# Two conditioned blocks: convolution, state-space scan, two attention kinds and feed-forwards

A Trainium2 kernel in raw Bass, and a series of changes to it. Each change is traced through the code, then its result is given.

Every engine's program walks the same list of matmul steps from `plan()`, two column blocks per step. SP streams the weights into three rotating `raw` buffers, and the PE multiplies into `acc` banks and M0 to M2, while M3 and M4 serve norms, scan scores, scan outputs and attention. ACT evaluates activations, squares and inverse roots; the DVE drains products into a four-slot ring `fr`; Pool forms low parts and scan products. Named counting semaphores order the engines. On the PE, `take(bank)` waits for the count that the bank's last user recorded in `free`.

## The inputs

The reference program's inputs, by name, type and shape:

~~~text
x: float32 [1, 256, 1024]
c: float32 [1, 1024]
w_ada: float32 [1, 1024, 6144]
b_ada: float32 [1, 6144]
ln1: float32 [1, 1024]
ln2: float32 [1, 1024]
w_in: float32 [1, 1024, 11296]
conv_w: float32 [1, 3, 1024]
ssm_conv_w: float32 [1, 4, 4096]
ssm_conv_b: float32 [1, 4096]
dt_bias: float32 [1, 32]
a_log: float32 [1, 32]
d_skip: float32 [1, 32]
ssm_norm_w: float32 [1, 2048]
w_conv_out: float32 [1, 1024, 1024]
w_ssm_out: float32 [1, 2048, 1024]
w_o: float32 [1, 1024, 1024]
w_up: float32 [1, 1024, 4096]
w_down: float32 [1, 4096, 1024]
final_norm: float32 [1024]
c_2: float32 [1, 1024]
ln1_g_2: float32 [1, 1024]
ln2_g_2: float32 [1, 1024]
w_ada_2: float32 [1, 1024, 6144]
b_ada_2: float32 [1, 6144]
w_in_2: float32 [1, 1024, 3080]
b_f_2: float32 [1, 8]
fox_qk_g_2: float32 [1, 2, 64]
diff_qk_g_2: float32 [1, 2, 64]
diff_lam_2: float32 [1, 4, 64]
diff_norm_g_2: float32 [1, 128]
w_out_2: float32 [1, 1024, 1024]
w_gate_2: float32 [1, 1024, 2816]
w_up_2: float32 [1, 1024, 2816]
w_down_2: float32 [1, 2816, 1024]
~~~

## The kernel

This version passes the check below. Parts that the changes do not touch are left out, as marked.

~~~python
from contextlib import ExitStack
import numpy as np
import concourse.bass as bass
from concourse import mybir
F32 = mybir.dt.float32
F32R = mybir.dt.float32r
I32 = mybir.dt.int32
ALU = mybir.AluOpType
ACT = mybir.ActivationFunctionType
AX_X = mybir.AxisListType.X
P = 128
T = 256
TT = T // P
D = 1024
KB = D // P
CW = 256
NB = CW // P
DSSM = 2 * D
HEADS = 32
GROUPS = 8
HD = 64
DFF1 = 4 * D
DFF2 = 2816
EPS = 1e-6
NEG = -1.0e30
LAM_INIT = 0.2
NRAW, NHL, NACC, NF = 3, 3, 3, 4
STAGGER = 448
C2_GAP = 4
NA0 = 2 * D // CW
U1, YC, YS, MG, U2, HID, U3, MX, U4, HID2 = 0, 8, 16, 32, 40, 48, 80, 88, 96, 104
class Step:
    def __init__(self, kind, j, part, kts, cols, act, kt0=0, k=0, nk=1):
        self.kind, self.j, self.part, self.kts, self.cols = kind, j, part, kts, cols
        self.act, self.kt0, self.k, self.nk = act, kt0, k, nk
        self.tokens_out = kind in ("dt", "fv", "dv", "fg")
        self.last = k == nk - 1
        self.g = None
        self.group = 1
        self.banks = None
        self.full = kts * cols == KB * CW
        self.tile = None
def plan():
    steps = []
    def add(kind, j, w, r0, rows, c0, cols, act, kt0=0, k=0, nk=1):
        steps.append(Step(kind, j, (w, r0, rows, c0, cols), rows // P, cols, act, kt0, k, nk))
    w_in = "w_in"
    GL, CB, CC, CX, Z, XBC = 0, 2 * D, 3 * D, 4 * D, 5 * D, 5 * D + DSSM
    DT = XBC + DSSM + 2 * GROUPS * P
# ... lines 50 to 128 left out
N_VEC = 3 * HEADS + 8 + 4 * HD
def param_rows(w):
# ... lines 131 to 141 left out
    for name in ("fox_qk_g_2", "diff_qk_g_2"):
        v = w[name][0]
        rows[1, at:at + 2, 0:HD] = v
        rows[1, at:at + 2, HD:P] = v
        at += 2
    rows[1, at:at + 1] = w["diff_norm_g_2"]
    rows[2] = w["ssm_conv_w"].reshape(P, P)
    cols = rows.transpose(2, 0, 1).reshape(P, 3 * P)
    vec = np.concatenate([w[name].reshape(-1) for name in ("dt_bias", "a_log", "d_skip", "b_f_2", "diff_lam_2")])
    return np.concatenate([cols, np.broadcast_to(vec, (P, N_VEC))], axis=1)
def build(nc, a, out):
    steps = plan()
    NS = len(steps)
    first = {}
    for n, s in enumerate(steps):
        first.setdefault((s.kind, s.j, s.k), n)
    start_of = {}
    for n, s in enumerate(steps):
        start_of.setdefault(s.kind, n)
    QK_ORDER = [(s.kind, s.j) for s in steps if s.kind in ("dq", "dk", "fq", "fk")]
    X0, C0, Z0, I0 = (start_of[k] for k in ("xbc", "cc", "z", "dq"))
    SCAN0 = C0 + 1
    SOFT_AT = X0 + 3
    NCOL = 12 * KB - NB * NA0
# ... lines 166 to 171 left out
    def col_ready(c):
        return col_step[c - NB * NA0 - 1] + 2
# ... lines 174 to 178 left out
    LO_NB = 1
# ... lines 180 to 186 left out
    with ExitStack() as ctx, ExitStack() as programs:
        def sb(name, shape, dt=F32, stack=ctx):
            return stack.enter_context(nc.sbuf_tensor(name, shape, dt))
        sems = {}
        class Sems:
            def __call__(self, name):
                if name not in sems:
                    sems[name] = ctx.enter_context(nc.semaphore(name))
                return sems[name]
        S = Sems()
# ... lines 197 to 217 left out
        hidl = sb("hidl", [P, 32, T], F32R, arena)
        arena.close()
        arena = ExitStack()
        qk = sb("qk", [P, 16, T], F32, arena)
        v = sb("v", [P, TT, D], F32, arena)
        mxh = sb("mxh", [P, KB, T], F32R, arena)
        mxl = sb("mxl", [P, KB, T], F32R, arena)
        arena.close()
        arena = ExitStack()
        ada_w = sb("ada_w", [P, NA0, NB, D], F32, arena)
        arena.close()
        sb("arena", [P, 18, D])
        xT = sb("xT", [P, KB, T])
        par_all = sb("par_all", [P, 3 * P + N_VEC])
        par = par_all[:, 0:3 * P].rearrange("p (a b) -> p a b", b=P)
        cact = sb("cact", [P, D])
        mod = sb("mod", [P, 96])
        gain = sb("gain", [P, 5, KB])
        small = sb("small", [P, 16])
        ident = sb("ident", [P, P])
        ones = sb("ones", [P, P])
        blk64 = sb("blk64", [P, P])
        tri = sb("tri", [P, T])
        mask_st = sb("mask_st", [P, P])
        mask_r = sb("mask_r", [P, P], F32R)
# ... lines 243 to 257 left out
        DIAG = [diag_a[:, 0, :], diag_a[:, 1, :], diag_b[:, 0, :], diag_b[:, 1, :]]
        arena = ExitStack()
        cum_t = sb("cum_t", [P, 3 * P], F32R, arena)
        arena.close()
        maps = sb("maps", [P, 3 * 2 * 3 * P])
        seg, ex, sc = (maps[:, i * 6 * P:(i + 1) * 6 * P].rearrange("p (a b) -> p a b", b=3 * P) for i in range(3))
        colw = sb("colw", [P, 2, D])
        nmx = sb("nmx", [P, 2, 2])
        qs = sb("qs", [P, 8])
        qr = sb("qr", [P, 8])
        qt = sb("qt", [P, 8])
        rs = sb("rs", [P, 4, 2])
        rr = sb("rr", [P, 4, 2])
        EX = [ex[:, 0, :], ex[:, 1, :]] + [t_[:, :, :].rearrange("p a b -> p (a b)")[:, 0:3 * P] for t_ in (gt, cct)]
        EXS = [ex[:, 0, :], ex[:, 1, :]] + [t_[:, :, :].rearrange("p a b -> p (a b)")[:, 0:3 * P] for t_ in (diag_a, rt)]
        dtr = cct[:, :, :].rearrange("p a b -> p (a b)")[:, 0:6 * TT * HEADS]\
            .rearrange("p (a b) -> p a b", b=TT * HEADS)
        dt_sb = sb("dt_sb", [P, TT, HEADS])
        dta = sb("dta", [P, TT, 2 * HEADS])
        nac = sb("nac", [P, TT, HEADS])
        hb = par_all[:, 3 * P:3 * P + 3 * HEADS].rearrange("p (a b) -> p a b", b=HEADS)
        nega = sb("nega", [P, HEADS])
        dsk = sb("dsk", [P, HEADS // 2])
        bf = par_all[:, 3 * P + 3 * HEADS:3 * P + 3 * HEADS + 8]
        lamw = par_all[:, 3 * P + 3 * HEADS + 8:3 * P + N_VEC].rearrange("p (a b) -> p a b", b=HD)
        nlf = sb("nlf", [P, TT, 8])
        fcum = sb("fcum", [P, TT, 8])
        acc = [ctx.enter_context(nc.psum_tensor(f"acc{i}", [P, 512], F32)) for i in range(NACC)]
        M0, M1, M2, M3, M4 = (ctx.enter_context(nc.psum_tensor(f"m{i}", [P, 512], F32)) for i in range(5))
        Z_BANK = [(M1, "M1"), (M2, "M2"), (M3, "M3"), (M0, "M0")]
        BANK = {f"acc{i}": b for i, b in enumerate(acc)} | {"M0": M0, "M1": M1, "M2": M2}
        ln_cols, ada_b = par[:, 0, 0:16], par[:, 0, 16:112]
        conv_w, norm_w, final_w = par[:, 1, 0:24], par[:, 1, 24:40], par[:, 1, 40:48]
        ln2_cols, ssm_b, qk_gain, dn_gain = par[:, 1, 48:64], par[:, 1, 64:96], par[:, 1, 96:100], par[:, 1, 100:101]
        ssm_w = par[:, 2, :]
        SH = [mod[:, 0:8], mod[:, 24:32], None, mod[:, 48:56], mod[:, 72:80]]
        SCL = [mod[:, 8:16], mod[:, 32:40], None, mod[:, 56:64], mod[:, 80:88]]
        GATE = [mod[:, 16:24], mod[:, 40:48], mod[:, 64:72], mod[:, 88:96]]
        LN = [ln_cols[:, 0:8], ln_cols[:, 8:16], None, ln2_cols[:, 0:8], ln2_cols[:, 8:16]]
        NORM_U = [U1, U2, None, U3, U4]
        NEG_LAM = small[:, 0:1]
# ... lines 299 to 310 left out
        def raw_of(n):
            return raw[:, n % NRAW, 0:steps[n].kts, 0:steps[n].cols]
        def wait_raw(eng, n):
            eng.wait_ge(S(f"raw_in{n % NRAW}"), 16 * (n // NRAW + 1))
        N_CONST = 28
        def drained(s, nb):
            i = NB * s.j + nb
            if s.kind in ("dq", "dk", "fq", "fk"):
                return "qk_raw", NB * QK_ORDER.index((s.kind, s.j)) + nb + 1
            return {
                "dt": ("dt_z", nb + 1), "fg": ("fg_z", nb + 1), "xbc": ("conv_done", i + 1), "cc": ("cc_out", i + 1),
                "cx": ("cx_in", i + 1), "cb": ("f_ready", YC + i + 1), "gc": ("gate", i + 1), "gs": ("gate", 9 + i),
                "co": ("gate_used", i + 1), "so": ("gate_used", 9 + i), "z": ("sz_done", i + 1),
                "wo": ("x_ready", i + 1), "dn": ("x_ready", KB + i + 1), "o2": ("x_ready", 3 * KB + i + 1),
                "d2": ("x_ready", 4 * KB + i + 1), "up": ("f_ready", HID + i + 1), "gt": ("silu_g", i + 1),
                "u2": ("f_ready", HID2 + i + 1), "dv": ("v_out", i + 1), "fv": ("v_out", 5 + i),
            }[s.kind]
        ROOT = {0: 1, 1: 2, 2: 3, 4: 5}
        SUMS = {0: KB, 1: KB + 1, 2: KB + 2, 4: KB + 3}
        def square_at(n, b, x=0):
            return {0: 0, 1: KB, 2: 2 * KB, 4: 4 * KB}[n] + (2 * b + x if n == 2 else b)
        def added_at(n, b, x=0):
            return {1: 0, 2: KB - 2, 4: 3 * (KB - 2)}[n] + (2 * (b - 1) + x if n == 2 else b - 1)
# ... lines 334 to 346 left out
        def split_late(n):
            return I0 <= n < start_of["o2"]
        def z_blocks(zs):
            return range(NB * (zs - 5), NB * (zs - 4)) if 5 <= zs < 13 else ()
        unfinished = [0]
# ... lines 352 to 360 left out
        def _(sp):
            sp.dma_start(cact[:, :], a["c_rows"][0:1, :].to_broadcast([P, D])).then_inc(S("c_in"), 16)
            sp.dma_start(par_all[:, :], a["params"]).then_inc(S("par_in"), 16)
            for item in stream:
                kind, n = item
                if kind == "col":
                    if n == C2COL:
                        sp.wait_ge(S("col_sum"), n)
                        sp.dma_start(cact[:, :], a["c_rows"][1:2, :].to_broadcast([P, D])).then_inc(S("c2_in"), 16)
                    if n >= 2:
                        sp.wait_ge(S("col_sum"), n - 1)
# ... lines 372 to 382 left out
                src = a["tiles"][s.tile] if s.full else a[f"rest{s.tile}"]
                sp.dma_start(raw_of(n), src.rearrange("p (k c) -> p k c", c=s.cols)).then_inc(S(f"raw_in{n % NRAW}"), 16)
            for b in range(KB):
                sp.wait_ge(S("x_ready"), 4 * KB + b + 1)
# ... lines 387 to 389 left out
        def _(pool):
            pool.memset(ident[:, :], 0.0).then_inc(S("pc"), 1)
            pool.memset(ones[:, :], 1.0).then_inc(S("pc"), 1)
            pool.memset(blk64[:, :], 0.0).then_inc(S("pc"), 1)
            pool.memset(tri[:, :], 1.0).then_inc(S("pc"), 1)
            pool.memset(mask_st[:, :], 0.0).then_inc(S("pc"), 1)
            pool.memset(mask_ts[:, :], 0.0).then_inc(S("pc"), 1)
# ... lines 397 to 421 left out
            pool.tensor_copy(mask_r[:, :], mask_st[:, :]).then_inc(S("pc"), 1)
            pool.tensor_copy(ident_r[:, :], ident[:, :]).then_inc(S("pc"), 1)
            pool.memset(eps_ones[:, :], EPS).then_inc(S("pc"), 1)
            pool.wait_ge(S("pc"), 24)
            none = ident[2 * HEADS:P, 0:1]
            pool.tensor_copy(pick[2 * HEADS:P, :], none.to_broadcast([P - 2 * HEADS, HEADS])).then_inc(S("pc"), 1)
            pool.wait_ge(S("pc"), 25)
            pool.tensor_copy(cum_t[2 * HEADS:P, :], none.to_broadcast([P - 2 * HEADS, 3 * P])).then_inc(S("pc"), 1)
            for i, o in enumerate((0, HEADS)):
                pool.wait_ge(S("pc"), 26 + i)
                pool.tensor_copy(pick[o:o + HEADS, :], ident[o:o + HEADS, o:o + HEADS]).then_inc(S("pc"), 1)
            pool.wait_ge(S("pc"), N_CONST)
            def add_squares(n, b):
                for x in range(2 if n == 2 else 1):
# ... lines 436 to 441 left out
                    else:
                        first = rt[:, x, :]
                        pool.wait_ge(S("sq_added"), added_at(n, b - 1, x) + 1)
                    pool.tensor_tensor(rt[:, x, :], first, sq[:, k % 4, :], ALU.add).then_inc(S("sq_added"), 1)
            def lo_part(i):
                hi, lo = dest(i)
                pool.wait_ge(S("act_hi"), i + 1)
                pool.tensor_tensor(lo, fr[:, i % NF, :], hi.bitcast(F32), ALU.subtract).then_inc(S("act_lo"), 1)
            def attn_tick(m):
                w = m - 1
                if w < 16:
                    pool.wait_ge(S("rr_ready"), w + 1)
                    if w >= 4:
                        pool.wait_ge(S("tr_done"), product_with(w - 4) + 1)
                    for t in range(TT):
                        ins = pool.tensor_scalar(DIAG[w % 4][:, t * P:(t + 1) * P], ident[:, :], rr[:, w % 4, t:t + 1],
                                                 None, ALU.mult)
                    ins.then_inc(S("diag_done"), 1)
                c = product_of(m - 5)
                if c is not None and c >= 4 and c % 2:
                    lo_part(MX + 4 + (c - 4) // 2)
                c = product_of(m - 6)
                if c is not None and c < 4:
                    lo_part(MX + c)
            for i in range(U1, YC):
                lo_part(i)
            for n in range(NS):
                s = steps[n]
                for nb in range(NB):
                    if (n, nb) in tick_at and tick_at[n, nb]:
                        attn_tick(tick_at[n, nb])
                    if s.kind == "cb":
                        lo_part(YC + NB * s.j + nb)
                    q = NB * (n - SCAN0) + nb
                    if 0 <= q < HEADS:
                        pool.wait_ge(S("exp_done"), q + 1)
                        pool.wait_ge(S("sc_done"), q // 4 + 1)
                        pool.tensor_tensor(EXS[q % 4], EXS[q % 4], sc[:, q // 4 % 2, :], ALU.mult).then_inc(S("mul_done"), 1)
                zs = n - Z0
                if 1 <= zs < 9:
                    k = 2 * (zs % 2)
                    pool.wait_ge(S("zsq"), NB * zs)
                    pool.tensor_tensor(sq[:, k, :], sq[:, k, :], sq[:, k + 1, :], ALU.add).then_inc(S("zpair"), 1)
                if 0 <= zs < 8:
                    for nb in range(NB):
                        b = NB * zs + nb
                        pool.wait_ge(S("sz_done"), b + 1)
                        pool.wait_ge(S("yadd_done"), b + 1)
                        pool.tensor_tensor(xs[:, b, :], xs[:, b, :], gt[:, nb, :], ALU.mult).then_inc(S("yz_done"), 1)
                for b in z_blocks(zs):
                    lo_part(YS + b)
                if s.kind == "so" and s.last:
                    for nb in range(NB):
# ... lines 495 to 519 left out
        def _(act):
# ... lines 521 to 527 left out
            def hi_part(i, shift=None):
                hi, _ = dest(i)
                x = fr[:, i % NF, :]
                act.wait_ge(S("f_ready"), i + 1)
                if shift is None:
                    act.activation(hi, x, ACT.Copy).then_inc(S("act_hi"), 1)
# ... lines 534 to 551 left out
            def log_exp_table():
                act.preload_act_table_set("natural_log_exp_and_others")
            def inverse_root(dst, sums, n, done):
                link(act.activation(dst, sums, ACT.Ln, bias=eps[:, 0:1], scale=1.0 / n))
                act.activation(dst, dst, ACT.Exp, scale=-0.5).then_inc(S(done), 1)
# ... lines 557 to 570 left out
            def link(ins):
                chain[0] += 1
                ins.then_inc(S("act_chain"), 1)
                act.wait_ge(S("act_chain"), chain[0])
# ... lines 575 to 599 left out
            def attn_tick(m):
                if m < 16:
                    b, e = m % 2, EX[m % 4]
                    act.wait_ge(S("mx_done"), m + 1)
                    if m >= 4:
                        act.wait_ge(S("tr_done"), product_with(m - 4) + 1)
                    act.activation(e[:, 0:P], seg[:, b, 0:P], ACT.Exp, bias=nmx[:, b, 0:1],
                                   accum_out=rs[:, m % 4, 0:1])
                    act.activation(e[:, P:3 * P], seg[:, b, P:3 * P], ACT.Exp, bias=nmx[:, b, 1:2],
                                   accum_out=rs[:, m % 4, 1:2]).then_inc(S("ex_done"), 1)
                c = product_of(m - 2)
                if c is not None:
                    act.wait_ge(S("tr_done"), c + 1)
                    if c >= 2:
                        act.wait_ge(S("pv_done"), c - 1)
                    act.activation(sc[:, c % 2, :], M3[:, 0:3 * P], ACT.Copy).then_inc(S("pt_done"), 1)
                c = product_of(m - 4)
                if c is not None and c < 4:
                    act.wait_ge(S("o_copied"), c + 1)
                    act.activation(sq[:, 0, :], cv[:, c % 2, :], ACT.Square).then_inc(S("osq"), 1)
                c = product_of(m - 5)
                if c is not None and c < 4:
                    act.wait_ge(S("osum"), c + 1)
                    if c:
                        act.wait_ge(S("f_ready"), MX + c)
                    inverse_root(sq[:, 1, :], M0[:, 0:T], P, "oroot")
                if c is not None and c >= 4 and c % 2:
                    hi_part(MX + 4 + (c - 4) // 2)
                c = product_of(m - 6)
                if c is not None and c < 4:
                    hi_part(MX + c)
            jq = 0
            pending = []
            for n in range(NS):
# ... lines 634 to 641 left out
                zs = n - Z0
                if 1 <= zs < 9:
                    for nb in range(NB):
                        act.wait_ge(S("yz_done"), NB * (zs - 1) + nb + 1)
                        if zs >= 3:
                            act.wait_ge(S("zsum_done"), zs - 2)
                        act.activation(sq[:, 2 * (zs % 2) + nb, :], xs[:, NB * (zs - 1) + nb, :],
                                       ACT.Square).then_inc(S("zsq"), 1)
                if zs in (5, 9):
                    log_exp_table()
                    act.wait_ge(S("zsum_done"), zs - 1)
                    for bank, _ in Z_BANK[0:2] if zs == 5 else Z_BANK[2:4]:
                        inverse_root(bank[:, :], bank[:, :], 2 * P, "zroot")
                for nb in range(NB):
                    bank = BANK[s.banks[nb]]
                    ps, free = bank[:, 0:T], S(drained(s, nb)[0])
                    takes = s.last and s.kind in ("xbc", "cc", "gc", "z", "gs", "up", "dq", "dk", "fq", "fk", "fv",
                                                  "dv", "gt")
                    if takes:
                        act.wait_ge(S("acc_ready"), s.g + nb + 1)
                    elif pending:
                        hi_part(pending.pop())
# ... lines 664 to 688 left out
                    if s.kind == "up":
                        i = NB * s.j + nb
                        if i >= 2:
                            act.wait_ge(S("f_ready"), HID + i - 1)
                        act.activation(gt[:, nb, :], ps, ACT.Relu).then_inc(S("relu"), 1)
                    if s.kind == "gt":
                        i = NB * s.j + nb
                        if i >= 2:
                            act.wait_ge(S("f_ready"), HID2 + i - 1)
                        act.activation(gt[:, nb, :], ps, ACT.Silu).then_inc(free, 1)
                    if s.kind in ("dq", "dk", "fq", "fk"):
                        b = {"dq": 0, "dk": 4, "fq": 8, "fk": 12}[s.kind] + NB * s.j + nb
                        if nb == 0 and QK_ORDER.index((s.kind, s.j)):
                            act.wait_ge(S("qsum_done"), QK_ORDER.index((s.kind, s.j)))
                        act.activation(sq[:, 2 + nb, :], ps, ACT.Square).then_inc(S("qsq"), 1)
                        act.activation(qk[:, b, :], ps, ACT.Copy).then_inc(free, 1)
                    if s.kind in ("fv", "dv"):
# ... lines 706 to 708 left out
                    if nb == 0 and prev in ("dq", "dk", "fq", "fk"):
                        jq += 1
                        act.wait_ge(S("qsum_done"), jq)
                        if jq > 1:
                            act.wait_ge(S("qbc_done"), jq - 1)
                        act.activation(qs[:, :], M0[:, 0:8], ACT.Copy).then_inc(S("qsum_read"), 1)
                        act.wait_ge(S("qsum_read"), jq)
                        inverse_root(qr[:, :], qs[:, :], HD, "qroot")
# ... lines 717 to 731 left out
                    if 0 <= q < HEADS:
                        if q % 4 == 0:
                            g = q // 4
                            act.wait_ge(S("scores"), g + 1)
                            if g == 0:
                                act.wait_ge(S("pc"), N_CONST)
                            if g >= 2:
                                act.wait_ge(S("mul_done"), 4 * (g - 1))
                            act.activation(sc[:, g % 2, :], M3[:, 0:3 * P], ACT.Copy).then_inc(S("sc_done"), 1)
                        if q == 0:
                            act.wait_ge(S("nac_done"), 1)
# ... lines 743 to 747 left out
                        act.activation(EXS[q % 4][:, T:T + P], bank[:, T:T + P], ACT.Exp, bias=nac[:, 1, q:q + 1])\
                           .then_inc(S("exp_done"), 1)
                    if (n, nb) in tick_at:
                        attn_tick(tick_at[n, nb])
# ... lines 752 to 772 left out
        def _(pe):
            free = {}
            def take(bank):
                if bank in free:
                    pe.wait_ge(S(free[bank][0]), free[bank][1])
            pe.wait_ge(S("pc"), N_CONST)
            def x_sum(n):
                take("M4")
                take("M3")
                if n == 0:
                    for i in range(KB):
                        pe.wait_ge(S("xsq"), i + 1)
                        pe.matmul(M4[:, 0:T], ones[:, :], sq[:, i % 4, :], start=(i == 0), stop=(i == KB - 1))\
                          .then_inc(S("xsum_done"), 1)
                else:
                    last = sq[:, square_at(n, KB - 1) % 4, :]
                    pe.wait_ge(S("sq_added"), added_at(n, KB - 2) + 1)
                    pe.matmul(M4[:, 0:T], ones[:, :], rt[:, 0, :], start=True, stop=False)
                    if n == 2:
                        last_w = sq[:, square_at(n, KB - 1, 1) % 4, :]
                        pe.wait_ge(S("sq_added"), added_at(n, KB - 2, 1) + 1)
                        pe.matmul(M3[:, T:2 * T], ones[:, :], rt[:, 1, :], start=True, stop=False)
                        pe.matmul(M3[:, T:2 * T], eps_ones[:, :], rt[:, 0, :], start=False, stop=False)
                        pe.wait_ge(S("xsq"), square_at(n, KB - 1) + 1)
                        pe.matmul(M3[:, T:2 * T], eps_ones[:, :], last, start=False, stop=False)
                        pe.matmul(M4[:, 0:T], ones[:, :], last, start=False, stop=True)
                        pe.wait_ge(S("xsq"), square_at(n, KB - 1, 1) + 1)
                        pe.matmul(M3[:, T:2 * T], ones[:, :], last_w, start=False, stop=True).then_inc(S("xsum_done"), 1)
                    else:
                        pe.wait_ge(S("xsq"), square_at(n, KB - 1) + 1)
                        pe.matmul(M4[:, 0:T], ones[:, :], last, start=False, stop=True).then_inc(S("xsum_done"), 1)
                free["M4"] = ("xroot", ROOT[n] + (n == 2))
                free["M3"] = ("f_ready", NORM_U[3 if n == 2 else n] + KB)
            def keep_busy(count):
                for _ in range(count):
                    pe.matmul(M1[:, 0:T], ones[:, :], tri[:, :], start=True, stop=True)
            x_sum(0)
            keep_busy(7)
            def product_part(n, nb, i):
                s = steps[n]
                H, L = operands(s.act)
# ... lines 814 to 855 left out
            def scan_slot(q):
                if q % 4 == 0 and q < HEADS:
# ... lines 858 to 861 left out
                    B, C = bct[:, g, :], bct[:, GROUPS + g, :]
                    pe.matmul(M3[:, 0:T], B[:, 0:P], C, start=True, stop=True)
                    pe.matmul(M3[:, T:T + P], B[:, P:T], C[:, P:T], start=True, stop=True).then_inc(S("scores"), 1)
                    free["M3"] = ("sc_done", g + 1)
                if q < HEADS:
# ... lines 867 to 869 left out
                    if q >= 2:
                        pe.wait_ge(S("exp_done"), q - 1)
                    pe.matmul(bank[:, 0:3 * P], pick[:, q:q + 1].to_broadcast([P, P]), cum_t[:, :], start=True,
                              stop=False)
# ... lines 874 to 877 left out
                if 0 <= h < HEADS and h % 2:
                    pe.wait_ge(S("mul_done"), h + 1)
                    take("M4")
                    pair = ((h - 1, 0), (h, HD))
# ... lines 882 to 888 left out
            def x_transpose(i):
                bank = ("M3", "M4")[i % 2]
                pe.wait_ge(S("silu_done"), 16 + i + 1)
                take(bank)
                b = (M3, M4)[i % 2]
                for t in range(TT):
                    ins = pe.transpose(b[:, t * P:(t + 1) * P], xs[:, i, t * P:(t + 1) * P], ident[:, :])
                ins.then_inc(S("xs_t"), 1)
                free[bank] = ("xdt_done", i + 1)
            def attn_tick(m):
                if m < 16:
                    bank = (M1, M2)[m % 2]
                    if m >= 2:
                        pe.wait_ge(S("l_done"), m - 1)
                    if m % 4 == 0:
                        pe.wait_ge(S("qk_done"), m + 4)
                    if m < 8:
                        qb, kb, o = m // 2, 4 + m // 2, HD * (m % 2)
                    else:
                        qb, kb, o = 8 + (m - 8) // 2, 12 + (m - 8) // 2, HD * (m % 2)
                    q, k = qk[o:o + HD, qb, :], qk[o:o + HD, kb, :]
                    fox = m >= 8
                    pe.matmul(bank[:, 0:P], q[:, 0:P], k[:, 0:P], start=True, stop=not fox)
                    if fox:
                        nl = [nlf[:, t, m - 8:m - 7].to_broadcast([P, P]) for t in range(TT)]
                        pe.wait_ge(S("nlf_done"), 1)
                        pe.matmul(bank[:, 0:P], nl[0], tri[:, 0:P], start=False, stop=True)
                    ins = pe.matmul(bank[:, P:3 * P], q[:, P:T], k, start=True, stop=not fox)
                    if fox:
                        pe.matmul(bank[:, P:3 * P], nl[0], tri[:, :], start=False, stop=False)
                        ins = pe.matmul(bank[:, 2 * P:3 * P], nl[1], tri[:, 0:P], start=False, stop=True)
                    ins.then_inc(S("s_done"), 1)
                c = product_of(m - 2)
                if c is not None:
                    w = m - 2
                    pe.wait_ge(S("diag_done"), w + 1)
                    take("M3")
                    pair = (w - 1, w) if c < 4 else (w,)
                    for i, t in enumerate((0, 1, 1)):
                        for w_ in pair:
                            ins = pe.matmul(M3[:, i * P:(i + 1) * P], EX[w_ % 4][:, i * P:(i + 1) * P],
                                            DIAG[w_ % 4][:, t * P:(t + 1) * P], start=(w_ == pair[0]), stop=(w_ == w))
                    ins.then_inc(S("tr_done"), 1)
                    free["M3"] = ("pt_done", c + 1)
                c = product_of(m - 3)
                if c is not None:
                    pe.wait_ge(S("pt_done"), c + 1)
                    pt = sc[:, c % 2, :]
                    pe.wait_ge(S("v_out"), NB * (c // 2 + 1 if c < 4 else 2 + c // 4))
                    if c < 4:
                        lo_, n_, o = 512 + c * P, P, 0
                    else:
                        lo_, n_, o = (c - 4) * HD, HD, HD * (c % 2)
                    if c < 4 or c % 2 == 0:
                        take("M4")
                    pe.matmul(M4[o:o + n_, 0:T], v[:, 0, lo_:lo_ + n_], pt[:, 0:T], start=True, stop=False)
                    pe.matmul(M4[o:o + n_, P:T], v[:, 1, lo_:lo_ + n_], pt[:, T:T + P], start=False, stop=True)\
                      .then_inc(S("pv_done"), 1)
                    if c < 4:
                        free["M4"] = ("o_copied", c + 1)
                    elif c % 2:
                        free["M4"] = ("f_ready", MX + 4 + (c - 4) // 2 + 1)
                c = product_of(m - 5)
                if c is not None and c < 4:
                    pe.wait_ge(S("osq"), c + 1)
                    take("M0")
                    pe.matmul(M0[:, 0:T], ones[:, :], sq[:, 0, :], start=True, stop=True).then_inc(S("osum"), 1)
                    free["M0"] = ("oroot", c + 1)
            jq = 0
            for n in range(NS):
                s = steps[n]
                for nb in range(NB):
                    products(n, nb)
                    if n == SOFT_AT + 2 and nb == 0:
                        pe.wait_ge(S("dta_done"), 1)
                        take("M3")
                        for t in range(TT):
                            o = M3[:, t * HEADS:(t + 1) * HEADS]
                            if t:
                                pe.matmul(o, ones[:, :], dta[:, 0, 0:HEADS], start=True, stop=False)
                            pe.matmul(o, tri[:, 0:P], dta[:, t, 0:HEADS], start=(t == 0), stop=True)
                        pe.matmul(M3[0:2 * HEADS, T:2 * T], dta[:, 0, :], tri[:, :], start=True, stop=False)
                        pe.matmul(M3[0:2 * HEADS, T + P:2 * T], dta[:, 1, :], tri[:, 0:P], start=False, stop=True)\
                          .then_inc(S("ac_done"), 1)
                        free["M3"] = ("cum_done", 1)
                    zs = n - Z0
                    slot = NB * (n - X0) + nb
                    if 18 <= slot < 34:
                        x_transpose(slot - 18)
                    if 0 <= NB * (n - SCAN0) + nb < HEADS + 2:
                        scan_slot(NB * (n - SCAN0) + nb)
                    if nb == 0 and n and steps[n - 1].kind in ("dq", "dk", "fq", "fk"):
                        take("M0")
                        pe.wait_ge(S("qsq"), NB * (jq + 1))
                        for i in range(NB):
                            for t in range(TT):
                                c = 4 * i + 2 * t
                                ins = pe.matmul(M0[:, c:c + 2], sq[:, 2 + i, t * P:(t + 1) * P], blk64[:, 0:P:HD],
# ... lines 987 to 1003 left out
                    if s.kind == "fq" and s.j == 0 and nb == 1:
                        pe.wait_ge(S("nlf_done"), 1)
                        take("M0")
                        for t in range(TT):
                            o = M0[:, t * 8:(t + 1) * 8]
                            if t:
                                pe.matmul(o, ones[:, :], nlf[:, 0, :], start=True, stop=False)
                            ins = pe.matmul(o, tri[:, 0:P], nlf[:, t, :], start=(t == 0), stop=True)
                        ins.then_inc(S("fc_done"), 1)
                        free["M0"] = ("fcum_done", 1)
                zs = n - Z0
                if 1 <= zs < 9:
                    g = zs - 1
                    bank, name = Z_BANK[g // 2]
                    if g % 2 == 0:
                        take(name)
                    if g in (0, 2):
                        pe.wait_ge(S("exp_done"), HEADS)
                    pe.wait_ge(S("zpair"), zs)
                    pe.matmul(bank[:, g % 2 * T:(g % 2 + 1) * T], ones[:, :], sq[:, 2 * (zs % 2), :], start=True, stop=True)\
                      .then_inc(S("zsum_done"), 1)
                    free[name] = ("f_ready", YS + 4 * (g // 2 + 1))
                if s.kind == "wo" and s.j == 3:
                    x_sum(1)
                    keep_busy(7)
                if s.kind == "dn" and s.j == 3 and s.last:
                    x_sum(2)
                    keep_busy(7)
                if s.kind == "fv" and s.j == 1:
                    for m in last_ticks:
                        attn_tick(m)
# ... lines 1035 to 1038 left out
        def _(dve):
            chain = [0]
            def link(ins):
                chain[0] += 1
                ins.then_inc(S("dve_chain"), 1)
                dve.wait_ge(S("dve_chain"), chain[0])
            def split_lo(n):
# ... lines 1046 to 1048 left out
                dve.tensor_tensor(lo, raw_of(n), hi.bitcast(F32), ALU.subtract).then_inc(S("lo_ready"), 1)
            def f_slot(i):
                if i >= NF:
                    dve.wait_ge(S("act_lo"), i - NF + 1)
                return fr[:, i % NF, :]
            def make_gain(n):
                link(dve.scalar_tensor_tensor(gain[:, n, :], SCL[n], 1.0, LN[n], ALU.add, ALU.mult))
            def x_norm(n):
                dve.wait_ge(S("xroot"), ROOT[n])
                m = 3 if n == 2 else n
                for b in range(KB):
# ... lines 1060 to 1062 left out
                    if b % 2:
                        link(ins)
                        ins = dve.tensor_scalar(f, f, SH[m][:, b:b + 1], None, ALU.add)
                    ins.then_inc(S("f_ready"), 1)
            def final_norm():
                dve.wait_ge(S("xroot"), ROOT[2] + 1)
# ... lines 1069 to 1095 left out
            def early_u(n):
                if n == 0:
                    dve.wait_ge(S("xroot"), 1)
                dve.scalar_tensor_tensor(f_slot(U1 + n), xT[:, n, :], gain[:, 0, n:n + 1], M3[:, 0:T], ALU.mult,
                                         ALU.mult).then_inc(S("f_ready"), 1)
            dve.wait_ge(S("pc"), N_CONST)
            dve.wait_ge(S("par_in"), 16)
# ... lines 1103 to 1123 left out
            for n in range(5, NA0):
                early_ada(n)
                early_u(n)
            dve.wait_ge(S("lam_exp"), 1)
            link(dve.tensor_tensor(small[:, 1:2], small[:, 5:6], small[:, 4:5], ALU.subtract))
            link(dve.tensor_scalar(small[:, 0:1], small[:, 1:2], -LAM_INIT, None, ALU.add))
            dve.wait_ge(S("nega"), 1)
            link(dve.tensor_scalar(nega[:, :], nega[:, :], -1.0, None, ALU.mult))
            def yadd_slot(q):
                if q >= 3 and q % 2:
                    p = (q - 3) // 2
                    dve.wait_ge(S("y_done"), 2 * p + 2)
                    dve.scalar_tensor_tensor(xs[:, p, :], xs[:, p, :], dsk[:, p:p + 1], M4[:, 0:T], ALU.mult,
                                             ALU.add).then_inc(S("yadd_done"), 1)
            def attn_tick(m):
                c = product_of(m - 6)
                if c is not None and c < 4:
                    dve.wait_ge(S("oroot"), c + 1)
                    dve.scalar_tensor_tensor(f_slot(MX + c), cv[:, c % 2, :], small[:, 8:9], sq[:, 1, :], ALU.mult,
                                             ALU.mult).then_inc(S("f_ready"), 1)
                w = m - 1
                if 0 <= w < 16:
                    r = rr[:, w % 4, :]
                    dve.wait_ge(S("ex_done"), w + 1)
                    if w >= 4:
                        dve.wait_ge(S("diag_done"), w - 3)
                    ins = dve.reciprocal(r, rs[:, w % 4, :])
                    if w < 8 and w % 2:
                        link(ins)
                        ins = dve.tensor_scalar(r, r, NEG_LAM, None, ALU.mult)
                    ins.then_inc(S("rr_ready"), 1)
                if m < 16:
                    b = m % 2
                    bank = (M1, M2)[b]
                    L = seg[:, b, :]
                    dve.wait_ge(S("s_done"), m + 1)
                    if m < 8:
                        slope = 2.0 ** (-8.0 * (m // 2 + 1) / 4)
                        link_l(dve.scalar_tensor_tensor(L, dist_ts[:, :], slope, bank[:, 0:3 * P], ALU.mult, ALU.add), m)
                    else:
                        f = m - 8
                        dve.scalar_tensor_tensor(L[:, 0:P], bank[:, 0:P], fcum[:, 0, f:f + 1], mask_ts[:, 0:P],
                                                 ALU.add, ALU.add)
                        link_l(dve.scalar_tensor_tensor(L[:, P:3 * P], bank[:, P:3 * P], fcum[:, 1, f:f + 1],
                                                        mask_ts[:, P:3 * P], ALU.add, ALU.add), m)
                    dve.tensor_reduce(nmx[:, b, 0:1], L[:, 0:P], AX_X, ALU.max, negate=True)
                    dve.tensor_reduce(nmx[:, b, 1:2], L[:, P:3 * P], AX_X, ALU.max, negate=True).then_inc(S("mx_done"), 1)
                c = product_of(m - 4)
                if c is not None and c < 4:
                    dve.wait_ge(S("pv_done"), c + 1)
                    dve.tensor_copy(cv[:, c % 2, :], M4[:, 0:T]).then_inc(S("o_copied"), 1)
                if c is not None and c >= 4 and c % 2:
                    dve.wait_ge(S("pv_done"), c + 1)
                    dve.tensor_copy(f_slot(MX + 4 + (c - 4) // 2), M4[:, 0:T]).then_inc(S("f_ready"), 1)
            def link_l(ins, m):
                ins.then_inc(S("l_done"), 1)
                dve.wait_ge(S("l_done"), m + 1)
            jq = 0
            for n in range(NS):
# ... lines 1183 to 1194 left out
                for nb in range(NB):
# ... lines 1196 to 1240 left out
                    if s.kind == "cb":
# ... lines 1242 to 1244 left out
                        dve.wait_ge(S("cx_done"), NB * s.j + nb + 1)
                        dve.tensor_tensor(f, ps, cv[:, nb, :], ALU.mult).then_inc(S("f_ready"), 1)
                    if s.kind == "co":
                        ready()
                        dve.wait_ge(S("gate"), NB * s.j + nb + 1)
                        dve.tensor_tensor(mc[:, NB * s.j + nb, :], ps, gt[:, nb, :], ALU.mult).then_inc(S("gate_used"), 1)
                    if s.kind == "so" and s.last:
# ... lines 1252 to 1256 left out
                        dve.tensor_tensor(f_slot(i), cv[:, nb, :], mc[:, NB * s.j + nb, :], ALU.add)\
                           .then_inc(S("f_ready"), 1)
                    for kind, gate in (("wo", 0), ("dn", 1), ("o2", 2), ("d2", 3)):
                        if s.kind == kind and s.last:
# ... lines 1261 to 1264 left out
                    if s.kind == "up":
                        i = HID + NB * s.j + nb
                        dve.wait_ge(S("relu"), NB * s.j + nb + 1)
                        dve.tensor_tensor(f_slot(i), ps, gt[:, nb, :], ALU.mult).then_inc(S("f_ready"), 1)
                    if s.kind == "u2":
                        i = HID2 + NB * s.j + nb
                        ready()
                        dve.wait_ge(S("silu_g"), NB * s.j + nb + 1)
                        dve.tensor_tensor(f_slot(i), ps, gt[:, nb, :], ALU.mult).then_inc(S("f_ready"), 1)
                    q = NB * (n - SCAN0) + nb
                    if 0 <= q < HEADS + 2:
# ... lines 1276 to 1309 left out
                if n == SOFT_AT:
# ... lines 1311 to 1313 left out
                    for t in range(TT):
                        ins = dve.tensor_tensor(dta[:, t, :].rearrange("p (a h) -> p a h", h=HEADS),
                                                dt_sb[:, t, :].unsqueeze(1).to_broadcast([P, 2, HEADS]),
                                                nega[:, :].unsqueeze(1).to_broadcast([P, 2, HEADS]), ALU.mult)
                    ins.then_inc(S("dta_done"), 1)
                if s.kind == "fg":
                    softplus(dtr[:, 1:6, 0:16], dtr[:, 0, 0:16], 1, -1.0)
                    dve.tensor_copy(nlf[:, :, :].rearrange("p a b -> p (a b)"), dtr[:, 5, 0:16])\
                       .then_inc(S("nlf_done"), 1)
                zs = n - Z0
                for b in z_blocks(zs):
                    g = b // NB
                    dve.wait_ge(S("zroot"), g // 2 + 1)
                    dve.scalar_tensor_tensor(f_slot(YS + b), xs[:, b, :], norm_w[:, b:b + 1],
                                             Z_BANK[g // 2][0][:, g % 2 * T:(g % 2 + 1) * T], ALU.mult,
                                             ALU.mult).then_inc(S("f_ready"), 1)
                for m in col_at.get(n - 1, ()):
                    c = NB * NA0 + m
                    if c == 48:
                        dve.wait_ge(S("cact"), 2)
                    dve.wait_ge(S(f"col_in{m % 2}"), 16 * (m // 2 + 1))
                    w = colw[:, m % 2, :]
                    dve.tensor_tensor_reduce(w, w, cact[:, :], 1.0, ada_b[:, c:c + 1], ALU.mult, ALU.add,
                                             mod[:, c:c + 1]).then_inc(S("col_sum"), 1)
# ... lines 1338 to 1352 left out
def kernel(**inputs):
# ... lines 1354 to 1373 left out
    for name, x in laid.items():
        x = _np.ascontiguousarray(x)
        arrays[f"in_{name}"] = x
        args[name] = nc.dram_tensor(f"in_{name}", x.shape, _mybir.dt.from_np(x.dtype), kind="ExternalInput").ap()
    out = nc.dram_tensor("out", (P, KB * T), F32, kind="ExternalOutput").ap()
# ... lines 1379 to 1382 left out
~~~

## The check

Each version is built for the chip and then run in the instruction-level simulator with its race detector on. The run must end, and the outputs must be finite and agree with the reference within bounds. A version can fail by a data race (a PSUM bank conflict among them), a semaphore race, a deadlock, NaN or inf, wrong values, a read of memory that it has not written, or a refusal by the build. The simulator fills memory that was never written with NaN and refuses most reads of bytes that still belong to an earlier tile.

## Change 1, to the kernel above

~~~diff
--- before.py
+++ after.py
@@ -266,6 +266,7 @@
         qs = sb("qs", [P, 8])
         qr = sb("qr", [P, 8])
         qt = sb("qt", [P, 8])
+        zr = sb("zr", [P, GROUPS, TT])
         rs = sb("rs", [P, 4, 2])
         rr = sb("rr", [P, 4, 2])
         EX = [ex[:, 0, :], ex[:, 1, :]] + [t_[:, :, :].rearrange("p a b -> p (a b)")[:, 0:3 * P] for t_ in (gt, cct)]
@@ -478,10 +479,6 @@
                         pool.wait_ge(S("sc_done"), q // 4 + 1)
                         pool.tensor_tensor(EXS[q % 4], EXS[q % 4], sc[:, q // 4 % 2, :], ALU.mult).then_inc(S("mul_done"), 1)
                 zs = n - Z0
-                if 1 <= zs < 9:
-                    k = 2 * (zs % 2)
-                    pool.wait_ge(S("zsq"), NB * zs)
-                    pool.tensor_tensor(sq[:, k, :], sq[:, k, :], sq[:, k + 1, :], ALU.add).then_inc(S("zpair"), 1)
                 if 0 <= zs < 8:
                     for nb in range(NB):
                         b = NB * zs + nb
@@ -649,9 +646,10 @@
                                        ACT.Square).then_inc(S("zsq"), 1)
                 if zs in (5, 9):
                     log_exp_table()
-                    act.wait_ge(S("zsum_done"), zs - 1)
-                    for bank, _ in Z_BANK[0:2] if zs == 5 else Z_BANK[2:4]:
-                        inverse_root(bank[:, :], bank[:, :], 2 * P, "zroot")
+                    g = zs - 5
+                    act.wait_ge(S("zsum_done"), g + 4)
+                    inverse_root(zr[:, g:g + 4, :], M3[:, 2 * g:2 * g + 8].rearrange("p (a b) -> p a b", b=TT), 2 * P,
+                                 "zroot")
                 for nb in range(NB):
                     bank = BANK[s.banks[nb]]
                     ps, free = bank[:, 0:T], S(drained(s, nb)[0])
@@ -895,6 +893,13 @@
                     ins = pe.transpose(b[:, t * P:(t + 1) * P], xs[:, i, t * P:(t + 1) * P], ident[:, :])
                 ins.then_inc(S("xs_t"), 1)
                 free[bank] = ("xdt_done", i + 1)
+            def z_spread(g):
+                take("M4")
+                pe.wait_ge(S("zroot"), g // 4 + 1)
+                for t in range(TT):
+                    ins = pe.matmul(M4[:, t * P:(t + 1) * P], zr[:, g, t:t + 1].to_broadcast([P, P]), ident[:, :], start=True, stop=True)
+                ins.then_inc(S("zbc_done"), 1)
+                free["M4"] = ("f_ready", YS + NB * (g + 1))
             def attn_tick(m):
                 if m < 16:
                     bank = (M1, M2)[m % 2]
@@ -972,6 +977,8 @@
                           .then_inc(S("ac_done"), 1)
                         free["M3"] = ("cum_done", 1)
                     zs = n - Z0
+                    if 5 <= zs < 13 and nb == 0:
+                        z_spread(zs - 5)
                     slot = NB * (n - X0) + nb
                     if 18 <= slot < 34:
                         x_transpose(slot - 18)
@@ -1013,16 +1020,16 @@
                         free["M0"] = ("fcum_done", 1)
                 zs = n - Z0
                 if 1 <= zs < 9:
-                    g = zs - 1
-                    bank, name = Z_BANK[g // 2]
-                    if g % 2 == 0:
-                        take(name)
-                    if g in (0, 2):
-                        pe.wait_ge(S("exp_done"), HEADS)
-                    pe.wait_ge(S("zpair"), zs)
-                    pe.matmul(bank[:, g % 2 * T:(g % 2 + 1) * T], ones[:, :], sq[:, 2 * (zs % 2), :], start=True, stop=True)\
-                      .then_inc(S("zsum_done"), 1)
-                    free[name] = ("f_ready", YS + 4 * (g // 2 + 1))
+                    if zs in (1, 5):
+                        take("M3")
+                    pe.wait_ge(S("zsq"), NB * zs)
+                    for t in range(TT):
+                        c = TT * (zs - 1) + t
+                        for i in range(NB):
+                            ins = pe.matmul(M3[:, c:c + 1], sq[:, 2 * (zs % 2) + i, t * P:(t + 1) * P], ones[:, 0:1],
+                                            start=(i == 0), stop=(i == 1))
+                    ins.then_inc(S("zsum_done"), 1)
+                    free["M3"] = ("zroot", 1 if zs < 5 else 2)
                 if s.kind == "wo" and s.j == 3:
                     x_sum(1)
                     keep_busy(7)
@@ -1323,9 +1330,8 @@
                 zs = n - Z0
                 for b in z_blocks(zs):
                     g = b // NB
-                    dve.wait_ge(S("zroot"), g // 2 + 1)
-                    dve.scalar_tensor_tensor(f_slot(YS + b), xs[:, b, :], norm_w[:, b:b + 1],
-                                             Z_BANK[g // 2][0][:, g % 2 * T:(g % 2 + 1) * T], ALU.mult,
+                    dve.wait_ge(S("zbc_done"), g + 1)
+                    dve.scalar_tensor_tensor(f_slot(YS + b), xs[:, b, :], norm_w[:, b:b + 1], M4[:, 0:T], ALU.mult,
                                              ALU.mult).then_inc(S("f_ready"), 1)
                 for m in col_at.get(n - 1, ()):
                     c = NB * NA0 + m
~~~

This change replaces the Pool pair-add and full-bank z sums with column sums in M3, small inverse roots in `zr`, and a PE `z_spread` that broadcasts them into M4 for the DVE. Two things are to be checked: whether M4 is free when each `z_spread` writes it and stays intact until both DVE reads end, and whether M3 keeps four groups' sums until `inverse_root` reads them.

`z_spread(g)` runs on the PE in step Z0+5+g and opens with `take("M4")`, the call by which each scan pair also enters M4. The starting kernel waits on this queue at zs 1 for all 32 `exp_done` counts, so scan slot 31 is issued by step Z0+1 and slot 33 by Z0+2. The second matmul raises `zbc_done` once per group; PE matmuls finish in program order, and the DVE waits for `g + 1`. Its two reads raise `f_ready` to 16+2g+1 and 16+2g+2. The record `YS + NB * (g + 1)` equals the second, so the next group enters M4 only after both reads.

The last scan scores enter M3 at slot 28, thus by step Z0, before the first sum. Group zs-1 owns M3 columns 2(zs-1) and 2(zs-1)+1. `start=(i == 0)` clears written bits over the bank, but the Trainium skill's PSUM page says data stay, and earlier columns are complete. ACT waits for `zsum_done` 4, reads columns 0 to 7 and raises `zroot` to 1, which `take("M3")` at zs 5 awaits. At zs 9 it waits for 8, reads columns 8 to 15 and raises `zroot` to 2. Every sum survives until it is read.

Verdict: it passes the check.

Result: the version passed the check.

## Change 2, on top of change 1

~~~diff
--- before.py
+++ after.py
@@ -285,7 +285,6 @@
         fcum = sb("fcum", [P, TT, 8])
         acc = [ctx.enter_context(nc.psum_tensor(f"acc{i}", [P, 512], F32)) for i in range(NACC)]
         M0, M1, M2, M3, M4 = (ctx.enter_context(nc.psum_tensor(f"m{i}", [P, 512], F32)) for i in range(5))
-        Z_BANK = [(M1, "M1"), (M2, "M2"), (M3, "M3"), (M0, "M0")]
         BANK = {f"acc{i}": b for i, b in enumerate(acc)} | {"M0": M0, "M1": M1, "M2": M2}
         ln_cols, ada_b = par[:, 0, 0:16], par[:, 0, 16:112]
         conv_w, norm_w, final_w = par[:, 1, 0:24], par[:, 1, 24:40], par[:, 1, 40:48]
@@ -479,6 +478,10 @@
                         pool.wait_ge(S("sc_done"), q // 4 + 1)
                         pool.tensor_tensor(EXS[q % 4], EXS[q % 4], sc[:, q // 4 % 2, :], ALU.mult).then_inc(S("mul_done"), 1)
                 zs = n - Z0
+                if 1 <= zs < 9:
+                    k = 2 * (zs % 2)
+                    pool.wait_ge(S("zsq"), NB * zs)
+                    pool.tensor_tensor(sq[:, k, :], sq[:, k, :], sq[:, k + 1, :], ALU.add).then_inc(S("zpair"), 1)
                 if 0 <= zs < 8:
                     for nb in range(NB):
                         b = NB * zs + nb
~~~

This change deletes the `Z_BANK` list and puts back the Pool addition that sums each pair of `sq` slots in place and increments `zpair`. Two things are to be checked: whether the Pool's write to `sq[:, k, :]` is ordered against the PE's column-sum matmuls on the same slots, and whether those matmuls count each square exactly once.

At zs 1 ACT writes the squares of group 0 into `sq` slots 2 and 3, raising `zsq` to 2. In the version it starts from, the PE waits `pe.wait_ge(S("zsq"), NB * zs)`, thus for 2, and reads slots 2 and 3 as the stationary operands of four matmuls. The restored Pool code has k = 2 and waits for the same `zsq` of 2, then writes `sq[:, k, :]` in place, which is slot 2. Both engines are released by the same count. The Pool's `zpair` increment comes after its write, and the PE's wait is on `zsq`, so it does not link the two; the PE's `zsum_done` is raised after its reads, and Pool does not wait on it before writing. The write to slot 2 is therefore unordered against the first matmul's read of it.

The matmuls add slots 2 and 3 themselves, over `i in range(NB)`. If Pool's sum lands first, slot 2 already holds both blocks, and slot 3 is counted twice in the group's mean. The harm is real on a chip too: the inverse root depends on which engine arrives first.

Verdict: it fails with a data race.

Result: the version failed with a data race.

~~~text
RaceCondition: Single-core race (core 0)
WRITE(sq) without proper synchronization with prior op READ(sq) which is PE instruction #1877, but this WRITE is only synchronized with PE instructions through #1820.
Prior Instruction I-4981 :  PE Matmult wait:S[zsq]>=2 out=[dt.float32@m3_set:[[512, 128], [1, 1]]] in=[dt.float32@ones_set:[[128, 128], [1, 1]], dt.float32@sq_set+512:[[1024, 128], [1, 128]]] start_tensor_calc=True stop_tensor_calc=False tile_size=(128, 128) tile_position=(0, 0) 
Current Instruction I-712 :  PL TensorTensor wait:S[zsq]>=2 out=[dt.float32@sq_set+512:[[1024, 128], [1, 256]]] in=[dt.float32@sq_set+512:[[1024, 128], [1, 256]], dt.float32@sq_set+768:[[1024, 128], [1, 256]]] op=AluOpType.add  update:S[zpair]++1
~~~

## Change 3, on top of change 1

~~~diff
--- before.py
+++ after.py
@@ -266,7 +266,6 @@
         qs = sb("qs", [P, 8])
         qr = sb("qr", [P, 8])
         qt = sb("qt", [P, 8])
-        zr = sb("zr", [P, GROUPS, TT])
         rs = sb("rs", [P, 4, 2])
         rr = sb("rr", [P, 4, 2])
         EX = [ex[:, 0, :], ex[:, 1, :]] + [t_[:, :, :].rearrange("p a b -> p (a b)")[:, 0:3 * P] for t_ in (gt, cct)]
@@ -479,6 +478,10 @@
                         pool.wait_ge(S("sc_done"), q // 4 + 1)
                         pool.tensor_tensor(EXS[q % 4], EXS[q % 4], sc[:, q // 4 % 2, :], ALU.mult).then_inc(S("mul_done"), 1)
                 zs = n - Z0
+                if 1 <= zs < 9:
+                    k = 2 * (zs % 2)
+                    pool.wait_ge(S("zsq"), NB * zs)
+                    pool.tensor_tensor(sq[:, k, :], sq[:, k, :], sq[:, k + 1, :], ALU.add).then_inc(S("zpair"), 1)
                 if 0 <= zs < 8:
                     for nb in range(NB):
                         b = NB * zs + nb
@@ -646,10 +649,9 @@
                                        ACT.Square).then_inc(S("zsq"), 1)
                 if zs in (5, 9):
                     log_exp_table()
-                    g = zs - 5
-                    act.wait_ge(S("zsum_done"), g + 4)
-                    inverse_root(zr[:, g:g + 4, :], M3[:, 2 * g:2 * g + 8].rearrange("p (a b) -> p a b", b=TT), 2 * P,
-                                 "zroot")
+                    act.wait_ge(S("zsum_done"), zs - 1)
+                    for bank, _ in Z_BANK[0:2] if zs == 5 else Z_BANK[2:4]:
+                        inverse_root(bank[:, :], bank[:, :], 2 * P, "zroot")
                 for nb in range(NB):
                     bank = BANK[s.banks[nb]]
                     ps, free = bank[:, 0:T], S(drained(s, nb)[0])
@@ -893,13 +895,6 @@
                     ins = pe.transpose(b[:, t * P:(t + 1) * P], xs[:, i, t * P:(t + 1) * P], ident[:, :])
                 ins.then_inc(S("xs_t"), 1)
                 free[bank] = ("xdt_done", i + 1)
-            def z_spread(g):
-                take("M4")
-                pe.wait_ge(S("zroot"), g // 4 + 1)
-                for t in range(TT):
-                    ins = pe.matmul(M4[:, t * P:(t + 1) * P], zr[:, g, t:t + 1].to_broadcast([P, P]), ident[:, :], start=True, stop=True)
-                ins.then_inc(S("zbc_done"), 1)
-                free["M4"] = ("f_ready", YS + NB * (g + 1))
             def attn_tick(m):
                 if m < 16:
                     bank = (M1, M2)[m % 2]
@@ -977,8 +972,6 @@
                           .then_inc(S("ac_done"), 1)
                         free["M3"] = ("cum_done", 1)
                     zs = n - Z0
-                    if 5 <= zs < 13 and nb == 0:
-                        z_spread(zs - 5)
                     slot = NB * (n - X0) + nb
                     if 18 <= slot < 34:
                         x_transpose(slot - 18)
@@ -1137,6 +1130,13 @@
             dve.wait_ge(S("nega"), 1)
             link(dve.tensor_scalar(nega[:, :], nega[:, :], -1.0, None, ALU.mult))
             def yadd_slot(q):
+                if q % 4 == 0 and q < HEADS:
+                    g = q // 4
+                    dve.wait_ge(S("scores"), g + 1)
+                    if g >= 2:
+                        dve.wait_ge(S("mul_done"), 4 * (g - 1))
+                    dve.tensor_tensor(sc[:, g % 2, 0:T], M3[:, 0:T], tri[:, :], ALU.mult)
+                    dve.tensor_tensor(sc[:, g % 2, T:3 * P], M3[:, T:3 * P], tri[:, 0:P], ALU.mult).then_inc(S("sc_done"), 1)
                 if q >= 3 and q % 2:
                     p = (q - 3) // 2
                     dve.wait_ge(S("y_done"), 2 * p + 2)
~~~

This change removes `zr` and `z_spread`, restores the Pool pair-add and the `Z_BANK` inverse roots on ACT, and makes `yadd_slot` write tri-masked scores from M3 into `sc`. Two things are to be checked: whether the DVE's waits on `zbc_done` are met by increments, and whether each `sc` slot has one ordered writer, with `sc_done` counting one increment per group.

`z_spread`, which held the increment of `zbc_done`, is deleted together with its call, while the DVE still executes `dve.wait_ge(S("zbc_done"), g + 1)` from zs 5. That wait would stay at 0 against 1. It is not the first fault met: the scan additions feeding the first four sums are issued by `yadd_slot` earlier on the same in-order queue, and slot 0 comes before them.

At slot 0, g is 0. The PE writes the scores into M3 and raises `scores` to 1. ACT waits for `scores` 1 and copies `M3[:, 0:3 * P]` into `sc[:, 0, :]`. The new DVE code also waits for `scores` 1 and reads `M3[:, 0:T]` into the same slot of `sc`. One count releases both, and neither waits for the other. The Trainium skill's PSUM page makes two engines reading one bank and quadrant together a collision, with wrong data on the chip, so the two M3 reads conflict.

The slot also has two unordered writers, and `sc_done` rises by 2 per group, so Pool's `q // 4 + 1` no longer identifies the group.

Verdict: it fails with a data race.

Result: the version failed with a data race.

~~~text
PsumBankConflict: PSUM bank conflict (core 0): DVE READ(m3) and the earlier Activation READ(m3) both use PSUM bank 6, partitions 0-31, and nothing orders them: the earlier instruction is Activation instruction #122 and engine DVE is only synchronized with Activation instructions through #121. Two engines may not access one 2048-byte PSUM bank within the same 32-partition quadrant at the same time, reads included and whether or not their bytes overlap (here partitions 0-127 on Activation and 0-127 on DVE): the bank is one single-ported RAM per partition and the hardware does not arbitrate. On trn2 the NEFF runs to completion and NRT reports TRAINIUM_NC_ERROR_TYPE_PSUM_COLLISION (NRT_EXEC_COMPLETED_WITH_ERR, code 1004), a colliding read can return corrupted data and a colliding Activation or DVE write is mostly dropped; measured for every pairing of a PE write, an Activation read or write and a DVE read or write in one block, clean across quadrants and across banks. Order the two with a semaphore wait, or put them on different banks. (neuron-cc's scheduler fences such pairs, in a pass concourse does not run; Tile serializes the accesses to each PSUM bank.)
[cut]
~~~
